# A change to a kernel

A Trainium2 kernel in raw Bass. Each change is traced through the code before it is run; then its result is given, and at the end why.

## The inputs

From the reference program:

~~~python
D_MODEL = 1024
BATCH = 1
SEQ = 512
DEPTH = 1
GRID_W = 64
HEAD_DIM_A = 128
N_Q_HEADS_A = 8
N_KV_HEADS_A = 2
ROPE_THETA = 10000.0
Q_BLOCK = 128
HEAD_DIM_B = 64
N_HEADS_PER_DIL = 4
DIL_PAIRS = ((128, 1), (512, 4), (2048, 16))
N_HEADS_B = N_HEADS_PER_DIL * len(DIL_PAIRS)
BAND_BLOCK = 64
N_REL_BUCKETS = 32
REL_MAX_DIST = 1024
D_FF = 4 * D_MODEL
D_PLE = 256
NORM_EPS = 1e-6
NEG_INF = -1e30
SPLIT_SIZES = (
    N_Q_HEADS_A * HEAD_DIM_A,
    N_KV_HEADS_A * HEAD_DIM_A,
    N_KV_HEADS_A * HEAD_DIM_A,
    N_HEADS_B * HEAD_DIM_B,
    N_HEADS_B * HEAD_DIM_B,
    N_HEADS_B * HEAD_DIM_B,
    D_MODEL,
    D_MODEL,
)
D_IN_PROJ = sum(SPLIT_SIZES)
MEM_LEN = 256
RET_HEADS = 4
RET_HEAD_DIM = 128
RET_WIDTH = RET_HEADS * RET_HEAD_DIM
DIFF_HEADS = 4
DIFF_HALF_DIM = 64
DIFF_V_DIM = 2 * DIFF_HALF_DIM
DIFF_WIDTH = DIFF_HEADS * DIFF_V_DIM
MIX_WIDTH = RET_WIDTH + DIFF_WIDTH
IN_COLS = 4 * RET_WIDTH + 3 * DIFF_WIDTH
MEM_HEADS = 4
D_FF_2 = 2816
EPS = 1e-6
def setup_inputs(seed=0):
    out = dict(first_inputs(seed))
    for name, value in second_inputs(seed + 1).items():
        if name != "x":
            out[name + "_2"] = value
    return out
def setup_inputs(seed=0):
    import zlib
    import numpy as np
    out = dict(_drawn_inputs(seed))
    spreads = {}
    factors = {'norm_mix_g': 6.079,
     'b_gate': 8.0,
     'q_norm_g': 8.0,
     'k_norm_g': 8.0,
     'norm_ple_g': 7.14,
     'norm_ffn1_2': 5.686,
     'ret_norm_2': 8.0,
     'diff_q_norm_2': 8.0,
     'diff_k_norm_2': 8.0,
     'diff_norm_2': 8.0,
     'norm_mem_q_2': 8.0,
     'norm_mem_kv_2': 8.0,
     'mem_q_norm_2': 8.0,
     'mem_k_norm_2': 8.0,
     'norm_ffn2_2': 8.0,
     'norm_out_2': 2.88}
    for name, (base, spread) in spreads.items():
        noise = np.random.default_rng([zlib.crc32(name.encode()), seed]).standard_normal(out[name].shape)
        drawn = base * np.exp(spread * noise) if base else spread * noise
        out[name] = __import__('jax').numpy.asarray(drawn.astype(out[name].dtype))
    for name, factor in factors.items():
        out[name] = (out[name] * factor).astype(out[name].dtype)
    return out
~~~

## The kernel

This version passes the check below. Parts that the changes do not touch are left out, as marked.

~~~python
import math
from contextlib import ExitStack
import concourse.bass as bass
import concourse.mybir as mybir
import numpy as np
P = 128
SEQ = 512
D = 1024
KT = D // P
F32 = mybir.dt.float32
F32R = mybir.dt.float32r
ALU = mybir.AluOpType
# ... lines 13 to 24 left out
STAGES = [
    ("b_proj", 18, 18), ("a_proj", 12, 12), ("gates", 16, 16), ("out_b", 2, 8), ("out_a", 8, 8), ("out", 8, 8),
# ... lines 27 to 32 left out
U0, G0 = {}, {}
_u = _g = 0
for _name, _units, _outs in STAGES:
    U0[_name], G0[_name] = _u, _g
# ... lines 37 to 39 left out
RAW = 6
assert UNITS % RAW == 0
STATS = (["x0", "k0", "k1"] + [f"q{h}" for h in range(HEADS_A)] + ["mlp", "ple", "f1", "fin", "mix", "mem"])
# ... lines 43 to 50 left out
RESIDUALS = {tag: i for i, tag in enumerate(["x0", "out", "ff2b", "ple_gate", "f1out_b", "mix_out", "mem_o", "f2out_b"])}
# ... lines 52 to 57 left out
for _name, _n in [("norm_mix_g", 8), ("norm_mlp_g", 8), ("norm_ple_g", 8), ("norm_ffn1_2", 8), ("norm_mix_2", 8),
# ... lines 59 to 70 left out
def counted(value):
    return max(value, 0) if isinstance(value, int) else value
def build(nc, wstream, xT, pT, memT, gains, mats, rope, hot, relb, decay, alibi, out):
    with ExitStack() as ctx:
        def sem(name):
            return ctx.enter_context(nc.semaphore(name))
        def sb(stack, name, shape, dt=F32):
            return stack.enter_context(nc.sbuf_tensor(name, shape, dt))
# ... lines 79 to 89 left out
        h1_hi = sb(ctx, "h1_hi", [P, KT, SEQ], F32R)
        h1_lo = sb(ctx, "h1_lo", [P, KT, SEQ], F32R)
        w_raw = sb(ctx, "w_raw", [P, RAW, KT, P])
        w_hi = sb(ctx, "w_hi", [P, 2, KT, P], F32R)
        w_lo = sb(ctx, "w_lo", [P, 2, KT, P], F32R)
        rstd = sb(ctx, "rstd", [P, SEQ])
        hr = sb(ctx, "hr", [P, SEQ])
        ssum = sb(ctx, "ssum", [P, SEQ])
# ... lines 98 to 100 left out
        with ExitStack() as first:
            btmp = sb(first, "btmp", [P, 16 * SEQ])
# ... lines 103 to 116 left out
        def g_col(name, i=0):
            c = GAINS[name]
            return gain[:, c + i:c + i + 1]
# ... lines 120 to 135 left out
        cos_t, sin_t = blk(btmp, 14), blk(btmp, 15)
        def v_raw(i):
            return blk(btmp, i)
        pS = [btmp[:, 6 * SEQ + 768 * j:6 * SEQ + 768 * (j + 1)] for j in range(2)]
        pT_b = [btmp[:, 9 * SEQ + 768 * j:9 * SEQ + 768 * (j + 1)] for j in range(2)]
        osb = [btmp[:, 12 * SEQ + 256 * j:12 * SEQ + 256 * (j + 1)] for j in range(2)]
        brow = btmp[0:4, 13 * SEQ:13 * SEQ + N_HOT]
# ... lines 143 to 147 left out
        alibi_s = btmp[:, 12 * SEQ:16 * SEQ].rearrange("p (h c) -> p h c", h=4)
        mem_raw = ar2[:, 12:16, :].rearrange("p a b -> p (a b)").rearrange("p (k t) -> p k t", k=KT)
        pt_2 = ar2[:, 0:4, :]
        rstd_mem = ar2[:, 30, MEM:2 * MEM]
        mem_k = ar2[:, 4:8, :].rearrange("p a b -> p (a b)").rearrange("p (k t) -> p k t", k=KT)
        mv_tok = ar2[:, 8:12, :].rearrange("p a b -> p (a b)").rearrange("p (k t) -> p k t", k=2)
        acc_t = ctx.enter_context(nc.psum_tensor("acc", [P, 2, SEQ], F32))
        sc_t = ctx.enter_context(nc.psum_tensor("sc", [P, 2, SEQ], F32))
        tp_t = ctx.enter_context(nc.psum_tensor("tp", [P, 2, SEQ], F32))
        ob = ctx.enter_context(nc.psum_tensor("ob", [P, SEQ], F32))
        st = ctx.enter_context(nc.psum_tensor("st", [P, SEQ], F32))
        acc = [acc_t[:, b, :] for b in range(2)]
        sc = [sc_t[:, b, :] for b in range(2)]
        tp = [tp_t[:, b, :] for b in range(2)]
        sc_w = sc_t[:].rearrange("p a b -> p (a b)")
        tp_w = tp_t[:].rearrange("p a b -> p (a b)")
        row_d = nc.dram_tensor("bias_rows", [4, N_HOT], F32).ap()
# ... lines 165 to 175 stand in the diff
        hr_used = sem("hr_used")
        S = {}
        def s(name):
            if name not in S:
                S[name] = sem(name)
            return S[name]
        scores, row_max, probs = sem("scores"), sem("row_max"), sem("probs")
        row_inv, turned, turned_copy = sem("row_inv"), sem("turned"), sem("turned_copy")
        h_hi, h_lo, h_sq, h_sum = sem("h_hi"), sem("h_lo"), sem("h_sq"), sem("h_sum")
        hid_hi_done, hid_lo_done = sem("hid_hi_done"), sem("hid_lo_done")
        pair_silu, pair_mul = sem("pair_silu"), sem("pair_mul")
        def blocks0(tag):
            return KT * RESIDUALS[tag]
        def sums0(tag):
            return (KT + 1) * RESIDUALS[tag]
        STATQ_HR = [q for q in STATS if q not in ("x0", "mlp", "ple", "f1", "mix", "mem", "memq", "f2", "out")]
        HRI = {q: i for i, q in enumerate(STATQ_HR)}
        def unit(pe, u, slot, dst, xh, xl, n_k=KT, start=True, stop=True, ready=None, k0=0, k1=KT, used=1):
            for half in range(2):
                ks = [k for k in range(4 * half, 4 * half + 4) if k < n_k and k0 <= k < k1]
                if not ks:
                    continue
                pe.wait_ge(w_split, 2 * u + half + 1)
                for k in ks:
                    if ready is not None and ready[1] + k > 0:
                        pe.wait_ge(ready[0], ready[1] + k)
                    first, last = start and k == 0, stop and k == n_k - 1
                    nc.tensor.matmul(dst, w_hi[:, slot, k, :], xh[:, k, :], start=first, stop=False)
                    nc.tensor.matmul(dst, w_hi[:, slot, k, :], xl[:, k, :], start=False, stop=False)
                    done = nc.tensor.matmul(dst, w_lo[:, slot, k, :], xh[:, k, :], start=False, stop=last)
                if k == min(4 * half + 3, n_k - 1) and used:
                    done.then_inc(w_used, used)
        def out1(pe, stage, n, b, xh, xl, n_k=KT, ready=None, width=SEQ):
            pe.wait_ge(acc_read, counted(G0[stage] + n - 1))
            unit(pe, U0[stage] + n, b, acc[b][:, 0:width], xh, xl, n_k=n_k, ready=ready)
        def part(pe, stage, n, k0, k1, used, ready):
            pe.wait_ge(acc_read, G0[stage] + n - 1)
            unit(pe, U0[stage] + n, n, acc[n], h2_hi, h2_lo, ready=ready, k0=k0, k1=k1, used=used)
        def out_loop(pe, stage, n0, n1, xh, xl, n_k=KT, width=SEQ):
            with pe.Fori(n0 // 2, n1 // 2) as i:
                for b in range(2):
                    pe.wait_ge(acc_read, counted(2 * i + (G0[stage] + b - 1)))
                    unit(pe, 2 * i + (U0[stage] + b), b, acc[b][:, 0:width], xh, xl, n_k=n_k)
        def out2(pe, stage, xh, xl, first_ready):
            pe.wait_ge(acc_read, counted(G0[stage] - 1))
            for j in range(2):
                unit(pe, U0[stage] + j, j, acc[0], xh[:, 8 * j:8 * j + 8, :], xl[:, 8 * j:8 * j + 8, :],
                     start=j == 0, stop=j == 1, ready=(hid_lo_done, first_ready + 8 * j + 1))
            pe.wait_ge(acc_read, G0[stage])
            for j in range(2):
                unit(pe, U0[stage] + 2 + j, j, acc[1], xh[:, 8 * j:8 * j + 8, :], xl[:, 8 * j:8 * j + 8, :],
                     start=j == 0, stop=j == 1)
            with pe.Fori(1, 4) as i:
                for b in range(2):
                    pe.wait_ge(acc_read, counted(2 * i + (G0[stage] + b - 1)))
                    for j in range(2):
                        unit(pe, 4 * i + (U0[stage] + 2 * b + j), j, acc[b], xh[:, 8 * j:8 * j + 8, :],
                             xl[:, 8 * j:8 * j + 8, :], start=j == 0, stop=j == 1)
        def stat_pe(pe, name, parts, waits, lhs=None, width=SEQ):
            q = STAT[name]
            pe.wait_ge(stat_v, q)
            for semaphore, value in waits:
                pe.wait_ge(semaphore, value)
            for j, part in enumerate(parts):
                m = nc.tensor.matmul(st[:, 0:width], ones if lhs is None else lhs, part,
                                     start=j == 0, stop=j == len(parts) - 1)
            m.then_inc(stat_sum, 1)
        def stat_act(act, name, dst, n, width=SEQ, total=None, eps="eps", ready=None):
            q = STAT[name]
            total = st if total is None else total
            act.wait_ge(*((stat_sum, q + 1) if ready is None else ready))
            if name in HRI:
                act.wait_ge(hr_used, HRI[name])
            nc.scalar.activation(dst, total[:, 0:width], ACT.Ln, bias=g_col(eps), scale=1.0 / n).then_inc(stat_ln, 1)
            act.wait_ge(stat_ln, q + 1)
            nc.scalar.activation(dst, dst, ACT.Exp, scale=-0.5).then_inc(stat_exp, 1)
            act.wait_ge(stat_exp, q + 1)
            act.wait_ge(stat_rstd, q)
            nc.scalar.activation(vb[:, 0:width], dst, ACT.Square).then_inc(stat_sq, 1)
            act.wait_ge(stat_sq, q + 1)
            nc.scalar.activation(dst, dst, ACT.Identity, scale=-0.5 / n).then_inc(stat_half, 1)
        def stat_v_dve(dve, name, n, width=SEQ, total=None, eps=EPS):
            total = st if total is None else total
            dve.wait_ge(stat_sq, STAT[name] + 1)
            nc.vector.scalar_tensor_tensor(vb[:, 0:width], total[:, 0:width], n * eps, vb[:, 0:width], ALU.add, ALU.mult).then_inc(stat_v, 1)
        def stat_newton_dve(dve, name, dst, n, width=SEQ):
# ... lines 262 to 264 left out
            nc.vector.scalar_tensor_tensor(dst, vb[:, 0:width], -3.0 * n, dst, ALU.add, ALU.mult).then_inc(stat_rstd, 1)
# ... lines 266 to 271 left out
        def split_act(act, tag, n, b, hi, gname, src_wait):
            act.wait_ge(*src_wait)
            act.nop(nofuse=True)
            if hi is not None:
                nc.scalar.activation(hi[:, n, :], x[:, n, :], ACT.Identity, scale=gain[:, GAINS[gname] + n:GAINS[gname] + n + 1] if isinstance(n, int) else gain[:, bass.ds(n + GAINS[gname], 1)]).then_inc(h_hi, 1)
            act.wait_ge(h_sum, counted(n + sums0(tag)))
            act.nop(nofuse=True)
            nc.scalar.activation(sq[:, b, :], x[:, n, :], ACT.Square).then_inc(h_sq, 1)
        def split_dve(dve, tag, n, b, hi, lo, gname):
            if hi is not None:
                dve.wait_ge(h_hi, n + (blocks0(tag) + 1))
                nc.vector.scalar_tensor_tensor(lo[:, n, :], x[:, n, :], gain[:, GAINS[gname] + n:GAINS[gname] + n + 1] if isinstance(n, int) else gain[:, bass.ds(n + GAINS[gname], 1)],
                                               hi[:, n, :].bitcast(F32), ALU.mult, ALU.subtract).then_inc(h_lo, 1)
            dve.wait_ge(h_sq, n + (blocks0(tag) + 1))
            dve.wait_ge(h_sum, n + (sums0(tag) + 1))
            nc.vector.tensor_tensor(ssum[:], ssum[:], sq[:, b, :], ALU.add).then_inc(h_sum, 1)
        def residual_act(act, stage, hi, gname):
            with act.Fori(0, 4) as i:
                for b in range(2):
                    n = 2 * i + b
                    split_act(act, stage, n, b, hi, gname, (acc_read, 2 * i + (G0[stage] + b + 1)))
        def residual_dve(dve, stage, coef, per_out, hi, lo, gname):
            nc.vector.memset(ssum[:], 0.0).then_inc(h_sum, 1)
            with dve.Fori(0, 4) as i:
                for b in range(2):
                    n = 2 * i + b
                    dve.wait_ge(w_used, 4 * per_out * i + 2 * (U0[stage] + per_out * (b + 1)))
                    nc.vector.scalar_tensor_tensor(x[:, n, :], acc[b], coef, x[:, n, :], ALU.mult, ALU.add).then_inc(acc_read, 1)
                    split_dve(dve, stage, n, b, hi, lo, gname)
        def partial_dve(dve, stage, coef, per_out):
            with dve.Fori(0, 4) as i:
                for b in range(2):
                    n = 2 * i + b
                    dve.wait_ge(w_used, 4 * per_out * i + 2 * (U0[stage] + per_out * (b + 1)))
                    nc.vector.scalar_tensor_tensor(x[:, n, :], acc[b], coef, x[:, n, :], ALU.mult, ALU.add).then_inc(acc_read, 1)
        def scaled_dve(dve, stage, n0, n1, dst, coef=None):
            with dve.Fori(n0 // 2, n1 // 2) as i:
                for b in range(2):
                    n = 2 * i + b
                    dve.wait_ge(w_used, 4 * i + 2 * (U0[stage] + b + 1))
                    if coef is None:
                        nc.vector.tensor_tensor(dst(n), acc[b], rstd[:], ALU.mult).then_inc(acc_read, 1)
                    else:
                        nc.vector.scalar_tensor_tensor(dst(n), acc[b], coef, rstd[:], ALU.mult, ALU.mult).then_inc(acc_read, 1)
        def scaled1(dve, stage, n, dst, r=None, width=SEQ):
            dve.wait_ge(w_used, 2 * (U0[stage] + n + 1))
            nc.vector.tensor_tensor(dst, acc[n % 2][:, 0:width], rstd[:] if r is None else r, ALU.mult).then_inc(acc_read, 1)
        def normed_pe(pe, stage, stat, src_tag, xh, xl, total, n_loop0=2):
            out1(pe, stage, 0, 0, xh, xl, ready=(h_lo, blocks0(src_tag) + 1))
            stat_pe(pe, stat, [ssum[:]], [(h_sum, sums0(src_tag) + KT + 1)])
            out1(pe, stage, 1, 1, xh, xl)
            if total > 2:
                out_loop(pe, stage, 2, total, xh, xl)
        def v_of(c, t):
            raw = v_raw(c)
# ... lines 327 to 352 left out
        def mixer_b_pe(pe):
# ... lines 354 to 366 left out
            pe.wait_ge(acc_read, G0["b_proj"] + 6)
# ... lines 368 to 372 left out
            pe.wait_ge(acc_read, G0["b_proj"] + 18)
# ... lines 374 to 397 left out
        def mixer_b_act(act):
            for c in range(6):
                act.wait_ge(s("b_vtr"), c + 1)
                nc.scalar.copy(vb_tok[:, c // 2, :, (c % 2) * P:(c % 2 + 1) * P],
                               tp[c % 2].rearrange("p (t c) -> p t c", t=4)).then_inc(s("b_v"), 1)
# ... lines 403 to 422 left out
        def mixer_b_dve(dve):
            def scored(st_):
# ... lines 425 to 429 left out
                nc.vector.tensor_tensor_reduce(pS[st_ % 2][:, 0:512], sc_w[:, 0:512], bias0[:, i, 3 - r:3 - r + SEQ], 1.0,
                                               LOWEST, ALU.add, ALU.max, mx[:, 0:1]).then_inc(s("b_tt0"), 1)
                nc.vector.tensor_tensor_reduce(pS[st_ % 2][:, 512:768], sc_w[:, 512:768], bias12[:, i, :], 1.0,
                                               LOWEST, ALU.add, ALU.max, mx[:, 1:2]).then_inc(s("b_tt"), 1)
# ... lines 434 to 470 left out
        def rope_sq_act(act, j):
# ... lines 472 to 474 left out
            nc.scalar.activation(sq[:, j % 2, :], z_a(item(j)), ACT.Square).then_inc(s("a_sq"), 1)
        def rope_dve(dve, j):
# ... lines 477 to 479 left out
            nc.vector.scalar_tensor_tensor(tmp[:, 0, :], z_a(item(j)), g_col(g), cos_t, ALU.mult, ALU.mult).then_inc(s("a_t1"), 1)
            dve.wait_ge(s("a_rot"), j + 1)
            nc.vector.scalar_tensor_tensor(tmp[:, 1, :], st[:], g_col(gr), sin_t, ALU.mult, ALU.mult).then_inc(s("a_rot_used"), 1)
            dve.wait_ge(s("a_t1"), j + 1)
            dve.wait_ge(s("a_rot_used"), j + 1)
            nc.vector.tensor_tensor(tmp[:, 2, :], tmp[:, 0, :], tmp[:, 1, :], ALU.add).then_inc(s("a_t2"), 1)
# ... lines 486 to 544 left out
        def mixer_a_act(act):
# ... lines 546 to 552 left out
            def copy_pt(h, qt):
# ... lines 554 to 556 left out
                nc.scalar.copy(pt_a[:, :, qt * P:(qt + 1) * P], tp[m % 2].rearrange("p (t c) -> p t c", t=QT)).then_inc(turned_copy, 1)
            def high(h):
                act.wait_ge(s("a_pv"), h + 1)
                nc.scalar.copy(h2_hi[:, h, :], ob[:]).then_inc(s("a_hi"), 1)
            for h in range(HEADS_A):
# ... lines 562 to 565 left out
                else:
                    for c in range(2):
                        act.wait_ge(s("a_vtr"), c + 1)
                        nc.scalar.copy(va_tok[:, :, c * P:(c + 1) * P], tp[c].rearrange("p (t c) -> p t c", t=4)).then_inc(s("a_v"), 1)
# ... lines 570 to 584 left out
        def mixer_a_dve(dve):
# ... lines 586 to 595 left out
            def low(h):
                dve.wait_ge(s("a_hi"), h + 1)
                nc.vector.tensor_tensor(h2_lo[:, h, :], ob[:], h2_hi[:, h, :].bitcast(F32), ALU.subtract).then_inc(s("a_lo"), 1)
# ... lines 599 to 615 left out
            for c in range(2):
                dve.wait_ge(s("m_obhi"), c + 1)
                nc.vector.tensor_tensor(h1_lo[:, c, :], ob_T[:, c, :], h1_hi[:, c, :].bitcast(F32), ALU.subtract).then_inc(s("m_oblo"), 1)
            low(HEADS_A - 1)
        def merge_pe(pe):
            pe.wait_ge(s("m_oblo"), 2)
            for n in range(8):
                u, half, first = U0["out_b"] + n // 4, (n // 2) % 2, 4 * ((n // 2) % 2) + 2 * (n % 2)
                pe.wait_ge(acc_read, counted(G0["out_b"] + n - 1))
                if n % 2 == 0:
                    pe.wait_ge(w_split, 2 * u + half + 1)
# ... lines 627 to 630 left out
                m.then_inc(w_used if n % 2 else s("ob_even"), 1)
# ... lines 632 to 634 left out
        def merge_act(act):
            act.wait_ge(acc_read, G0["gates"] + 16)
            for n in range(8, 16):
                nc.scalar.activation(gate_z(n), gate_z(n), ACT.Sigmoid, bias=g_col("b_gate", n)).then_inc(s("m_gb"), 1)
            for n in range(8):
                nc.scalar.activation(gate_z(n), gate_z(n), ACT.Sigmoid, bias=g_col("b_gate", n)).then_inc(s("m_ga"), 1)
# ... lines 641 to 644 left out
        def merge_dve(dve):
            for n in range(8):
                if n % 2:
                    dve.wait_ge(w_used, 2 * U0["out_b"] + n // 2 + 1)
# ... lines 649 to 651 left out
                nc.vector.tensor_tensor(gate_z(8 + n), acc[n % 2], gate_z(8 + n), ALU.mult).then_inc(acc_read, 1)
            for n in range(8):
                dve.wait_ge(w_used, 2 * (U0["out_a"] + n + 1))
                dve.wait_ge(s("m_ga"), n + 1)
                dve.wait_ge(s("m_sum"), n)
                nc.vector.tensor_tensor(tmp[:, 2, :], acc[n % 2], gate_z(n), ALU.mult).then_inc(acc_read, 1)
                dve.wait_ge(acc_read, G0["out_a"] + n + 1)
                dve.wait_ge(s("m_lo"), counted(n - 1))
                nc.vector.tensor_tensor(tmp[:, n % 2, :], tmp[:, 2, :], gate_z(8 + n), ALU.add).then_inc(s("m_sum"), 1)
                dve.wait_ge(s("m_hi"), n + 1)
                dve.wait_ge(s("m_sum"), n + 1)
                nc.vector.tensor_tensor(h1_lo[:, n, :], tmp[:, n % 2, :], h1_hi[:, n, :].bitcast(F32), ALU.subtract).then_inc(s("m_lo"), 1)
        def relu2_act(act, tag, n):
            with act.Fori(0, n // 2) as i:
                for b in range(2):
# ... lines 667 to 670 left out
                    nc.scalar.activation(sq[:, b, :], tmp[:, b, :], ACT.Square).then_inc(s("relu_sq"), 1)
                    act.wait_ge(s("relu_sq"), 2 * i + (HIDDEN0[tag] + b + 1))
                    act.nop(nofuse=True)
                    nc.scalar.copy(hid_hi[:, bass.ds(2 * i + b, 1), :], sq[:, b:b + 1, :]).then_inc(hid_hi_done, 1)
        def relu2_dve(dve, tag, n):
            with dve.Fori(0, n // 2) as i:
                for b in range(2):
                    dve.wait_ge(w_used, 4 * i + 2 * (U0[tag] + b + 1))
                    nc.vector.scalar_tensor_tensor(tmp[:, b, :], acc[b], 0.0, rstd[:], ALU.max, ALU.mult).then_inc(acc_read, 1)
                    dve.wait_ge(hid_hi_done, 2 * i + (HIDDEN0[tag] + b + 1))
                    nc.vector.tensor_tensor(hid_lo[:, bass.ds(2 * i + b, 1), :], sq[:, b:b + 1, :],
                                            hid_hi[:, bass.ds(2 * i + b, 1), :].bitcast(F32), ALU.subtract).then_inc(hid_lo_done, 1)
# ... lines 683 to 685 left out
        def ple_pe(pe):
            pe.wait_ge(s("p_lo"), 2)
            for n in range(KT):
                pe.wait_ge(s("p_x"), counted(n - 1))
                for j in range(2 + KT):
# ... lines 691 to 696 left out
                    else:
# ... lines 698 to 700 left out
                        if n == 0:
                            pe.wait_ge(h_lo, blocks0("ff2b") + 1 + k)
# ... lines 703 to 705 left out
                    if pos % 4 == 3:
                        m.then_inc(w_used, 1)
# ... lines 708 to 717 left out
        def p_split_dve(dve):
            for c in range(2):
                dve.wait_ge(s("p_hi"), c + 1)
                nc.vector.tensor_tensor(p_lo[:, c, :], tmp[:, c, :], p_hi[:, c, :].bitcast(F32), ALU.subtract).then_inc(s("p_lo"), 1)
        def ple_act(act):
            stat_act(act, "ple", rstd[:], D)
            for n in range(KT):
# ... lines 725 to 727 left out
                act.wait_ge(h_lo, blocks0("ple_gate") + n)
                nc.scalar.activation(tp[0], x[:, n, :], ACT.Identity, scale=gain2[:, n:n + 1]).then_inc(s("p_xg"), 1)
# ... lines 730 to 845 left out
        def d_norm_dve(dve, j):
            z = a2((dq0, dk0)[j % 2] + j // 2)
            stat_newton_dve(dve, d_stat_name(j), hr[:], 64)
            nc.vector.scalar_tensor_tensor(z, z, g_col(("dq", "dk")[j % 2]), hr[:], ALU.mult, ALU.mult).then_inc(s("d_qk"), 1)
# ... lines 850 to 852 left out
        def d_scored_dve(dve, h, qt, m):
# ... lines 854 to 860 left out
            nc.vector.tensor_tensor_reduce(p_d[m][(e // 2) % 2][:, 0:w], sc[m][:, 0:w], alibi_s[:, h, SEQ - w:SEQ], 1.0,
                                           -LOWEST, ALU.add, ALU.min, mx[:, e % 8:e % 8 + 1]).then_inc(row_max, 1)
        def retention_pe(pe):
# ... lines 864 to 875 left out
            for h in range(4):
# ... lines 877 to 899 left out
                nc.tensor.matmul(tp[0], ones, tmp[:, 0, :], start=True, stop=True).then_inc(s("r_mu"), 1)
# ... lines 901 to 905 left out
        def ret_low_dve(dve, h):
            dve.wait_ge(s("r_hi"), h + 1)
            dve.wait_ge(s("r_m"), h + 1)
            nc.vector.tensor_tensor(h2_lo[:, h, :], tmp[:, 2, :], h2_hi[:, h, :].bitcast(F32), ALU.subtract).then_inc(s("r_lo"), 1)
        def retention_act(act):
            for h in range(4):
                act.wait_ge(s("r_vtr"), h + 1)
                nc.scalar.copy(a2(rv0 + h), tp[h % 2]).then_inc(s("r_v"), 1)
            def dsq(j):
# ... lines 915 to 917 left out
                nc.scalar.activation(sq[:, j % 2, :], a2((dq0, dk0)[j % 2] + j // 2), ACT.Square).then_inc(s("d_sq"), 1)
            for h in range(4):
# ... lines 920 to 928 left out
                nc.scalar.activation(ssum[:], tmp[:, 1, :], ACT.Square).then_inc(s("r_sq"), 1)
# ... lines 930 to 933 left out
        def retention_dve(dve):
# ... lines 935 to 946 left out
            for h in range(4):
# ... lines 948 to 956 left out
                nc.vector.tensor_copy(tmp[:, 0, :], ob[:]).then_inc(s("r_o"), 1)
# ... lines 958 to 961 left out
                nc.vector.scalar_tensor_tensor(tmp[:, 1, :], tp[0], -1.0 / 128, tmp[:, 0, :], ALU.mult, ALU.add).then_inc(s("r_xc"), 1)
# ... lines 963 to 975 left out
                nc.vector.scalar_tensor_tensor(tmp[:, 0, :], tmp[:, 1, :], g_col("ret"), hr[:], ALU.mult, ALU.mult).then_inc(s("r_y"), 1)
# ... lines 977 to 983 left out
        def mem_in_act(act):
# ... lines 985 to 988 left out
            for n in range(8):
                act.wait_ge(s("mem_sum"), n)
                nc.scalar.activation(sq[:, n % 2, 0:MEM], mem_raw[:, n, :], ACT.Square).then_inc(s("mem_sq"), 1)
# ... lines 992 to 1004 left out
        def ret_proj_dve(dve):
            nc.vector.memset(ssum[:, 0:MEM], 0.0).then_inc(s("mem_sum"), 1)
            for u in range(12):
                scaled1(dve, "ret_proj", u, a2(dv0 + u) if u < 4 else a2(u - 4))
                if 1 <= u <= 4:
                    for n in range(2 * u - 2, 2 * u):
                        dve.wait_ge(s("mem_sq"), n + 1)
                        dve.wait_ge(s("mem_sum"), n + 1)
                        nc.vector.tensor_tensor(ssum[:, 0:MEM], ssum[:, 0:MEM], sq[:, n % 2, 0:MEM], ALU.add).then_inc(s("mem_sum"), 1)
# ... lines 1014 to 1019 left out
                if u >= 8:
                    for n in range(2 * u - 16, 2 * u - 14):
                        dve.wait_ge(s("mem_hi"), n + 1)
                        nc.vector.tensor_tensor(mem_lo[:, n, :], mem_raw[:, n, :], mem_hi[:, n, :].bitcast(F32),
                                                ALU.subtract).then_inc(s("mem_lo"), 1)
# ... lines 1025 to 1032 left out
        def mem_v_unit(pe, j):
            u, slot = U0["mem_v"] + j, j % 2
            for half in range(2):
                k = 2 * (j % 4) + half
                pe.wait_ge(w_split, 2 * u + half + 1)
# ... lines 1038 to 1045 left out
                done.then_inc(w_used, 1)
# ... lines 1047 to 1091 left out
        def diff_act(act):
# ... lines 1093 to 1099 left out
            def inv(h, qt):
# ... lines 1101 to 1103 left out
                nc.scalar.activation(p0, p0, ACT.Identity, scale=rl[:, e % 8:e % 8 + 1]).then_inc(s("d_p0"), 1)
            def copy_pt(h, qt):
# ... lines 1106 to 1108 left out
                nc.scalar.copy(pt_2[:, 0:qt + 1, qt * P:(qt + 1) * P],
                               tp[e % 2][:, 0:(qt + 1) * P].rearrange("p (t c) -> p t c", c=P)).then_inc(turned_copy, 1)
            def o_copy(h):
                act.wait_ge(s("d_pv"), h + 1)
                act.wait_ge(s("d_y"), h)
                nc.scalar.copy(tmp[:, 0, :], ob[:]).then_inc(s("d_o"), 1)
            def o_sq(h):
                act.wait_ge(s("d_o"), h + 1)
                nc.scalar.activation(sq[:, h % 2, :], tmp[:, 0, :], ACT.Square).then_inc(s("d_osq"), 1)
            def k_sq(h):
# ... lines 1119 to 1123 left out
                nc.scalar.activation(tmp[:, 2, :].rearrange("p (b t) -> p b t", b=2), mem_k[:, 2 * h:2 * h + 2, :],
                                     ACT.Square).then_inc(s("mk_sq"), 1)
# ... lines 1126 to 1131 left out
            def v_copy(c):
                act.wait_ge(w_used, 2 * (U0["mem_v"] + 4 * c + 4))
                for t in range(2):
                    nc.scalar.copy(mv_tok[:, t, c * SEQ:(c + 1) * SEQ], acc[t]).then_inc(acc_read, 1)
# ... lines 1136 to 1165 left out
        def diff_dve(dve):
# ... lines 1167 to 1174 left out
            def combine(h, qt):
# ... lines 1176 to 1180 left out
                nc.vector.scalar_tensor_tensor(p0, p1, rl[:, k + 1:k + 2], p0, ALU.mult, ALU.add).then_inc(s("d_a"), 1)
            def k_norm(h):
                stat_dve(dve, f"mk{h}", hr[:, 0:MEM], 256, MEM)
                for c in range(2):
                    z = mem_k[:, 2 * h + c, :]
                    nc.vector.scalar_tensor_tensor(z, z, g_col("mk", c), hr[:, 0:MEM], ALU.mult, ALU.mult).then_inc(s("mk_done"), 1)
                dve.wait_ge(s("mk_done"), 2 * h + 2)
                dve.sem_inc(hr_used, 1)
            def o_norm(h):
# ... lines 1190 to 1192 left out
                nc.vector.scalar_tensor_tensor(tmp[:, 1, :], tmp[:, 0, :], g_col("do"), hr[:], ALU.mult, ALU.mult).then_inc(s("d_y"), 1)
# ... lines 1194 to 1196 left out
                nc.vector.tensor_tensor(h2_lo[:, 4 + h, :], tmp[:, 1, :], h2_hi[:, 4 + h, :].bitcast(F32), ALU.subtract).then_inc(s("d_lo"), 1)
            for tile in range(4 * QT):
# ... lines 1199 to 1206 left out
                if tile < 8:
                    dve.wait_ge(w_used, 2 * (U0["mem_k"] + tile + 1))
                    nc.vector.tensor_copy(mem_k[:, tile, :], acc[tile % 2][:, 0:MEM]).then_inc(acc_read, 1)
# ... lines 1210 to 1234 left out
        def mix_out_dve(dve):
            nc.vector.memset(ssum[:], 0.0).then_inc(h_sum, 1)
            dve.wait_ge(acc_read, G0["mix_out"])
            for n in range(8):
                dve.wait_ge(w_used, 2 * (U0["mix_out"] + n + 1))
                nc.vector.tensor_tensor(x[:, n, :], acc[n % 2], x[:, n, :], ALU.add).then_inc(acc_read, 1)
                split_dve(dve, "mix_out", n, n % 2, h1_hi, h1_lo, "norm_mem_q_2")
        def mem_pe(pe):
# ... lines 1243 to 1258 left out
            def turn(h, qt):
# ... lines 1260 to 1262 left out
                for kt in range(2):
                    t = nc.tensor.transpose(tp[m % 2][:, kt * P:(kt + 1) * P], a2(28 + m % 2)[:, kt * P:(kt + 1) * P], ident)
                t.then_inc(turned, 1)
            o_bank = (ob, st)
# ... lines 1267 to 1278 left out
            out1(pe, "mem_q", 2, 0, h1_hi, h1_lo)
            score(0, 0)
            score(0, 1)
            for h in range(4):
                if 2 * h + 3 < 8:
                    out1(pe, "mem_q", 2 * h + 3, 1, h1_hi, h1_lo)
# ... lines 1285 to 1292 left out
                if 2 * h + 4 < 8:
                    out1(pe, "mem_q", 2 * h + 4, 0, h1_hi, h1_lo)
                elif h == 2:
# ... lines 1296 to 1308 left out
            out_loop(pe, "mem_o", 2, 8, h2_hi, h2_lo)
        def mem_act(act):
            stat_act(act, "memq", rstd[:], D)
            def q_sq(n):
# ... lines 1313 to 1315 left out
                nc.scalar.activation(sq[:, n % 2, :], a2(12 + n), ACT.Square).then_inc(s("mq_sq"), 1)
# ... lines 1317 to 1322 left out
            def copy_pt(h, qt):
# ... lines 1324 to 1326 left out
                nc.scalar.copy(pt_2[:, 0:2, qt * P:(qt + 1) * P], tp[m % 2][:, 0:MEM].rearrange("p (t c) -> p t c", t=2)).then_inc(turned_copy, 1)
            def high(h, c):
                act.wait_ge(s("n_pv"), 2 * h + c + 1)
                nc.scalar.copy(h2_hi[:, 2 * h + c, :], (ob, st)[c][:]).then_inc(s("n_hi"), 1)
            q_sq(0)
            q_sq(1)
            stat_act(act, "mq0", hr[:], 256)
            exp(0, 0)
            exp(0, 1)
            for h in range(4):
# ... lines 1337 to 1343 left out
                if h < 3:
                    stat_act(act, f"mq{h + 1}", hr[:], 256)
# ... lines 1346 to 1353 left out
        def mem_dve(dve):
            stat_dve(dve, "memq", rstd[:], D)
            def q_norm(h):
                stat_dve(dve, f"mq{h}", hr[:], 256)
                for c in range(2):
                    z = a2(12 + 2 * h + c)
                    nc.vector.scalar_tensor_tensor(z, z, g_col("mq", c), hr[:], ALU.mult, ALU.mult).then_inc(s("mq_done"), 1)
# ... lines 1361 to 1373 left out
            def low(h, c):
                dve.wait_ge(s("n_hi"), 2 * h + c + 1)
                nc.vector.tensor_tensor(h2_lo[:, 2 * h + c, :], (ob, st)[c][:], h2_hi[:, 2 * h + c, :].bitcast(F32), ALU.subtract).then_inc(s("n_lo"), 1)
# ... lines 1377 to 1386 left out
                    scaled1(dve, "mem_q", 2 * h + 3, a2(12 + 2 * h + 3))
                top(h, 2)
                top(h, 3)
                norm(h, 2)
                norm(h, 3)
                if h < 3:
                    q_norm(h + 1)
                if 2 * h + 4 < 8:
                    scaled1(dve, "mem_q", 2 * h + 4, a2(12 + 2 * h + 4))
                if h < 3:
                    top(h + 1, 0)
                    top(h + 1, 1)
                low(h, 0)
                low(h, 1)
            residual_dve(dve, "mem_o", 1.0, 1, h1_hi, h1_lo, "norm_ffn2_2")
        block = ctx.enter_context(nc.Block())
# ... lines 1403 to 1414 stand in the diff
            for j in range(4, RAW):
                sp.dma_start(w_raw[:, j], wstream[j]).then_inc(w_landed[j], 16)
            with sp.Fori(1, UNITS // RAW) as i:
                for j in range(RAW):
                    sp.wait_ge(w_split, 2 * RAW * i + 2 * (j - RAW) + 2)
                    sp.dma_start(w_raw[:, j], wstream[RAW * i + j]).then_inc(w_landed[j], 16)
            for n in range(KT):
                sp.wait_ge(s("y_done"), n + 1)
                sp.dma_start(out[:, n, :], x[:, n, :]).then_inc(s("stored"), 16)
            sp.wait_ge(s("stored"), 16 * KT)
        def split_unit(pool, i, j):
# ... lines 1426 to 1433 stand in the diff
                nc.gpsimd.tensor_scalar(w_hi[:, slot, ks, :], w_raw[:, raw, ks, :], 1.0, 0.0, ALU.mult, ALU.add).then_inc(w_rounded, 1)
                pool.wait_ge(w_rounded, 2 * RAW * i + 2 * j + half + 1)
                nc.gpsimd.tensor_tensor(w_lo[:, slot, ks, :], w_raw[:, raw, ks, :], w_hi[:, slot, ks, :].bitcast(F32),
                                        ALU.subtract).then_inc(w_split, 1)
        @block.gpsimd
        def _(pool):
            for j in range(RAW):
                split_unit(pool, 0, j)
            with pool.Fori(1, UNITS // RAW) as i:
                for j in range(RAW):
                    split_unit(pool, i, j)
# ... lines 1445 to 1464 stand in the diff
            pe.wait_ge(s("lam_exp"), 1)
            mixer_b_pe(pe)
            mixer_a_pe(pe)
            merge_pe(pe)
            out1(pe, "out", 0, 0, h1_hi, h1_lo, ready=(s("m_lo"), 1))
            out1(pe, "out", 1, 1, h1_hi, h1_lo)
            out_loop(pe, "out", 2, 8, h1_hi, h1_lo)
            normed_pe(pe, "ff1a", "mlp", "out", h2_hi, h2_lo, 16)
            out2(pe, "ff2a", hid_hi, hid_lo, HIDDEN0["ff1a"])
            out_loop(pe, "ff1b", 0, 16, h2_hi, h2_lo)
            out2(pe, "ff2b", hid_hi, hid_lo, HIDDEN0["ff1b"])
            ple_pe(pe)
            swiglu_pe(pe, "f1", "ple_gate", "f1", h2_hi, h2_lo)
            ret_proj_pe(pe)
            retention_pe(pe)
            pe.wait_ge(s("mem_lo"), 8)
            diff_pe(pe)
            mix_out_pe(pe)
            mem_pe(pe)
            swiglu_pe(pe, "f2", "mem_o", "f2", h1_hi, h1_lo)
            stat_pe(pe, "out", [ssum[:]], [(h_sum, sums0("f2out_b") + KT + 1)])
        @block.scalar
        def _(act):
            ln_exp_tables()
# ... lines 1489 to 1504 stand in the diff
            act.wait_ge(s("row_copied"), 4)
            act.dma_start(row_d, brow).then_inc(s("row_out"), 16)
            act.wait_ge(s("row_out"), 16)
            act.dma_start(btmp[:, 14 * SEQ:16 * SEQ], rope).then_inc(s("rope_in"), 16)
            for h in range(4):
                act.dma_start(skew0_d[h], bass.AP(row_d.tensor, h * N_HOT, [[0, P], [1, ROW0]])).then_inc(s("rows_rep"), 16)
                act.dma_start(skew1_d[h].rearrange("g p n -> p g n"),
                              bass.AP(row_d.tensor, h * N_HOT + ROW0, [[0, P], [ROW1, 2], [1, ROW1]])).then_inc(s("rows_rep"), 16)
            act.wait_ge(s("rows_rep"), 16 * 8)
            for h in range(4):
                act.dma_start(bias0[:, h, :], bass.AP(skew0_d, h * P * ROW0 + 508, [[SKEW0, P], [1, W_BIAS0]])).then_inc(s("bias_in"), 16)
                for g in range(2):
                    act.dma_start(bias12[:, h, g * P:(g + 1) * P],
                                  bass.AP(skew1_d, (2 * h + g) * P * ROW1 + P - 1, [[SKEW1, P], [1, P]])).then_inc(s("bias_in"), 16)
            act.wait_ge(s("lam_sum"), 1)
# ... lines 1520 to 1524 left out
            stat_act(act, "mlp", rstd[:], D)
# ... lines 1526 to 1531 left out
            stat_act(act, "mix", rstd[:], D)
# ... lines 1533 to 1538 left out
            stat_act(act, "out", rstd[:], D)
        @block.vector
        def _(dve):
            nc.vector.memset(relb_s[32:33, :], 1.0).then_inc(s("relb_one"), 1)
            nc.vector.memset(ssum[:], 0.0).then_inc(h_sum, 1)
            for count in (hid_lo_done, pair_mul):
                dve.sem_inc(count, 1)
            dve.wait_ge(gain_in, 16)
            c = GAINS["lam"]
            f = GAINS["final"]
            f1 = GAINS["norm_ffn1_2"]
            nc.vector.tensor_tensor(gain2[:], gain[:, f:f + KT], gain[:, f1:f1 + KT], ALU.mult).then_inc(s("gain2_done"), 1)
            for name, cols, scale in (("q_g", 2, HD_A ** -0.5), ("dq", 1, -(64 ** -0.5)), ("mq", 2, 256 ** -0.5),
                                      ("do", 1, 1.0 - LAM_INIT)):
                col = GAINS[name]
                nc.vector.tensor_scalar(gain[:, col:col + cols], gain[:, col:col + cols], scale, None,
# ... lines 1555 to 1569 stand in the diff
            nc.vector.tensor_tensor(lam_t[:, 2:3], lam_t[:, 1:2], lam_t[:, 0:1], ALU.subtract).then_inc(s("lam_diff"), 1)
            dve.wait_ge(s("lam_diff"), 1)
            nc.vector.tensor_scalar(lam_t[:, 3:4], lam_t[:, 2:3], LAM_INIT, None, ALU.subtract).then_inc(s("lam_ready"), 1)
            mixer_b_dve(dve)
            mixer_a_dve(dve)
            merge_dve(dve)
            residual_dve(dve, "out", 1.0, 1, h2_hi, h2_lo, "norm_mlp_g")
            stat_dve(dve, "mlp", rstd[:], D)
            relu2_dve(dve, "ff1a", 16)
            partial_dve(dve, "ff2a", 1.0, 2)
            relu2_dve(dve, "ff1b", 16)
            p_split_dve(dve)
            residual_dve(dve, "ff2b", 1.0, 2, h1_hi, h1_lo, "norm_ple_g")
            ple_dve(dve)
            swiglu_dve(dve, "f1", "f1", h1_hi, h1_lo, "norm_mix_2")
            stat_dve(dve, "mix", rstd[:], D)
# ... lines 1586 to 1591 left out
            stat_dve(dve, "out", rstd[:], D)
            for n in range(KT):
                nc.vector.scalar_tensor_tensor(x[:, n, :], x[:, n, :], g_col("norm_out_2", n), rstd[:], ALU.mult, ALU.mult).then_inc(s("y_done"), 1)
# ... lines 1595 to 1671 left out
def weight_stream(v):
# ... lines 1673 to 1684 left out
    for half in range(2):
        u = fill(dst, u, v["w_ff1"][0][:, 2048 * half:2048 * half + 2048])
        u = fill_long(dst, u, v["w_ff2"][0][2048 * half:2048 * half + 2048])
# ... lines 1688 to 1766 left out
~~~

## The check

Each version is built for the chip and then run in the instruction-level simulator with its race detector on. The run must end, and the outputs must be finite and agree with the reference within bounds. A version can fail by a data race, a semaphore race, a deadlock, NaN or inf, wrong values, a read of memory that it has not written, or a refusal by the build. The simulator fills memory that was never written with NaN and refuses most reads of bytes that still belong to an earlier tile. The race detector takes semaphore waits and drains, with what follows from them, as order. Queue order serves between TensorE's matmuls and transposes, except in the row-tile case below; on another engine it does not order a compute instruction's write after an earlier compute instruction's read, whatever the distance. It also counts as data races, when nothing orders them, two engines on one PSUM bank and 32-partition quadrant, reads included; two matmuls from different row tiles of one tiling mode into one bank and quadrant; and two Pool instructions in which different Q7 cores both read or both write the same 16 partitions, the cores being counted from each operand's start partition. A wait on an engine's compute instruction covers its earlier compute instructions. Most reads of SBUF or PSUM bytes last written under another tensor's name are refused, padding included.

## Change 1, to the kernel above

~~~diff
--- before.py
+++ after.py
@@ -165,11 +165,12 @@
         skew0_d = nc.dram_tensor("bias_skew0", [4, P, ROW0], F32)
         skew1_d = nc.dram_tensor("bias_skew1", [4, 2, P, ROW1], F32)
         w_landed = [sem(f"w_landed{i}") for i in range(RAW)]
+        w_first = sem("w_first")
         w_rounded = sem("w_rounded")
         w_split = sem("w_split")
         w_used = sem("w_used")
         acc_read = sem("acc_read")
-        x_in = [sem(f"x_in{i}") for i in range(4)]
+        x_in = [sem(f"x_in{i}") for i in range(KT)]
         gain_in, mat_in, hot_in, relb_in = sem("gain_in"), sem("mat_in"), sem("hot_in"), sem("relb_in")
         stat_sum, stat_v, stat_ln, stat_exp = sem("stat_sum"), sem("stat_v"), sem("stat_ln"), sem("stat_exp")
         stat_sq, stat_half, stat_rstd = sem("stat_sq"), sem("stat_half"), sem("stat_rstd")
@@ -1403,12 +1404,16 @@
         @block.sync
         def _(sp):
             sp.dma_start(gain[:], gains).then_inc(gain_in, 16)
-            sp.dma_start(w_raw[:, 0], wstream[0]).then_inc(w_landed[0], 16)
-            for j in range(4):
-                sp.dma_start(x[:, 2 * j:2 * j + 2, :], xT[:, 2 * j:2 * j + 2, :]).then_inc(x_in[j], 16)
+            sp.dma_start(w_raw[:, 0, 0:4, :], wstream[0][:, 0:4, :]).then_inc(w_first, 16)
+            for n in range(2):
+                sp.dma_start(x[:, n, :], xT[:, n, :]).then_inc(x_in[n], 16)
+            sp.dma_start(w_raw[:, 0, 4:8, :], wstream[0][:, 4:8, :]).then_inc(w_first, 16)
+            for n in range(2, KT):
+                sp.dma_start(x[:, n, :], xT[:, n, :]).then_inc(x_in[n], 16)
+            sp.dma_start(w_raw[:, 1], wstream[1]).then_inc(w_landed[1], 16)
             sp.dma_start(mat_a[:], mats[:, 0:2, :]).then_inc(mat_in, 16)
             sp.dma_start(mat_b[:], mats[:, 2:4, :]).then_inc(mat_in, 16)
-            for j in range(1, 4):
+            for j in range(2, 4):
                 sp.dma_start(w_raw[:, j], wstream[j]).then_inc(w_landed[j], 16)
             sp.dma_start(hot_s, hot).then_inc(hot_in, 16)
             sp.dma_start(relb_s[0:32, :], relb).then_inc(relb_in, 16)
@@ -1426,8 +1431,11 @@
             raw, slot = j, j % 2
             for half in range(2):
                 ks = slice(4 * half, 4 * half + 4)
-                if half == 0:
-                    pool.wait_ge(w_landed[raw], 16 * i + 16)
+                if raw == 0 and isinstance(i, int):
+                    pool.wait_ge(w_first, 16 * half + 16)
+                    pool.nop(nofuse=True)
+                elif half == 0:
+                    pool.wait_ge(w_landed[raw], 16 * i + (16 if raw else 0))
                     pool.nop(nofuse=True)
                 pool.wait_ge(w_used, counted(2 * RAW * i + 2 * j + half - 3))
                 pool.nop(nofuse=True)
@@ -1445,20 +1453,22 @@
         @block.tensor
         def _(pe):
             out1(pe, "b_proj", 0, 0, h1_hi, h1_lo, ready=(h_lo, blocks0("x0") + 1))
+            out1(pe, "b_proj", 1, 1, h1_hi, h1_lo)
+            pe.wait_ge(mat_in, 32)
+            stat_pe(pe, "x0", [ssum[:]], [(h_sum, sums0("x0") + KT + 1)])
+            unit(pe, U0["b_proj"] + 2, 0, tp[0], h1_hi, h1_lo)
             pe.wait_ge(s("relb_one"), 1)
             pe.wait_ge(relb_in, 16)
             pe.wait_ge(hot_in, 16)
             for j in range(2):
                 nc.tensor.matmul(sc[j][0:4, :], relb_s[:, 0:4], hot_s[:, j * SEQ:(j + 1) * SEQ], start=True, stop=True).then_inc(s("row_made"), 1)
-            pe.wait_ge(mat_in, 32)
-            stat_pe(pe, "x0", [ssum[:]], [(h_sum, sums0("x0") + KT + 1)])
+            out1(pe, "b_proj", 3, 1, h1_hi, h1_lo)
             pe.wait_ge(s("row_copied"), 2)
             for g in range(2):
                 m = nc.tensor.matmul(sc[g][0:4, 0:ROW1], relb_s[:, 4 + 4 * g:8 + 4 * g],
                                      hot_s[:, ROW0 + g * ROW1:ROW0 + (g + 1) * ROW1], start=True, stop=True)
             m.then_inc(s("row_made"), 1)
-            out1(pe, "b_proj", 1, 1, h1_hi, h1_lo)
-            out_loop(pe, "b_proj", 2, 18, h1_hi, h1_lo)
+            out_loop(pe, "b_proj", 4, 18, h1_hi, h1_lo)
             pe.wait_ge(s("row_copied"), 4)
             pe.wait_ge(s("lam_prod"), 1)
             nc.tensor.matmul(sc[1][:, 0:2], ones, lam_t[:, 0:2], start=True, stop=True).then_inc(s("lam_sum"), 1)
@@ -1489,16 +1499,19 @@
             for count in (hid_hi_done, pair_silu, s("relu_sq")):
                 act.sem_inc(count, 1)
             act.wait_ge(gain_in, 16)
-            for n in range(KT):
-                act.wait_ge(x_in[n // 2], 16)
-                nc.scalar.activation(h1_hi[:, n, :], x[:, n, :], ACT.Identity, scale=g_col("norm_mix_g", n)).then_inc(h_hi, 1)
-            for n in range(KT):
-                split_act(act, "x0", n, n % 2, None, None, (x_in[n // 2], 16))
+            sq_x = [tp[1], ob[:]]
+            for n in range(KT + 1):
+                if n < KT:
+                    act.wait_ge(x_in[n], 16)
+                    nc.scalar.activation(h1_hi[:, n, :], x[:, n, :], ACT.Identity, scale=g_col("norm_mix_g", n)).then_inc(h_hi, 1)
+                if n:
+                    act.wait_ge(h_sum, n - 1)
+                    nc.scalar.activation(sq_x[(n - 1) % 2], x[:, n - 1, :], ACT.Square).then_inc(h_sq, 1)
+            stat_act(act, "x0", rstd[:], D)
             act.wait_ge(s("row_made"), 1)
             nc.scalar.copy(brow[:, 0:SEQ], sc[0][0:4, :]).then_inc(s("row_copied"), 1)
             act.wait_ge(s("row_made"), 2)
             nc.scalar.copy(brow[:, SEQ:2 * SEQ], sc[1][0:4, :]).then_inc(s("row_copied"), 1)
-            stat_act(act, "x0", rstd[:], D)
             act.wait_ge(s("row_made"), 3)
             for g in range(2):
                 nc.scalar.copy(brow[:, ROW0 + g * ROW1:ROW0 + (g + 1) * ROW1], sc[g][0:4, 0:ROW1]).then_inc(s("row_copied"), 1)
@@ -1555,15 +1568,21 @@
                                         ALU.mult).then_inc(s("gain_scaled"), 1)
             dve.wait_ge(s("gain_scaled"), 4)
             nc.vector.tensor_tensor(lam_t[:, 0:2], gain[:, c:c + 2], gain[:, c + 2:c + 4], ALU.mult).then_inc(s("lam_prod"), 1)
-            for n in range(KT):
-                dve.wait_ge(h_hi, n + 1)
-                nc.vector.scalar_tensor_tensor(h1_lo[:, n, :], x[:, n, :], g_col("norm_mix_g", n), h1_hi[:, n, :].bitcast(F32),
-                                               ALU.mult, ALU.subtract).then_inc(h_lo, 1)
-            for n in range(KT):
-                split_dve(dve, "x0", n, n % 2, None, None, None)
+            sq_x = [tp[1], ob[:]]
+            for n in range(KT + 1):
+                if n < KT:
+                    dve.wait_ge(h_hi, n + 1)
+                    nc.vector.scalar_tensor_tensor(h1_lo[:, n, :], x[:, n, :], g_col("norm_mix_g", n), h1_hi[:, n, :].bitcast(F32),
+                                                   ALU.mult, ALU.subtract).then_inc(h_lo, 1)
+                if n:
+                    dve.wait_ge(h_sq, n)
+                    dve.wait_ge(h_sum, n)
+                    nc.vector.tensor_tensor(ssum[:], sq_x[(n - 1) % 2], ssum[:], ALU.add).then_inc(h_sum, 1)
             stat_dve(dve, "x0", rstd[:], D)
-            dve.wait_ge(s("row_out"), 16)
-            scaled_dve(dve, "b_proj", 0, 6, lambda n: btmp[:, bass.ds(n * SEQ, SEQ)])
+            for n in range(4):
+                dve.wait_ge(w_used, 2 * (U0["b_proj"] + n + 1))
+                nc.vector.tensor_tensor(v_raw(n), tp[0] if n == 2 else acc[n % 2], rstd[:], ALU.mult).then_inc(acc_read, 1)
+            scaled_dve(dve, "b_proj", 4, 6, lambda n: btmp[:, bass.ds(n * SEQ, SEQ)])
             scaled_dve(dve, "b_proj", 6, 12, lambda n: ar[:, bass.ds(n * SEQ + 8 * SEQ, SEQ)], coef=HD_B ** -0.5)
             scaled_dve(dve, "b_proj", 12, 18, lambda n: ar[:, bass.ds(n * SEQ + 8 * SEQ, SEQ)])
             dve.wait_ge(s("lam_exp"), 1)
~~~

### Trace

1. The diff, hunk by hunk.
   - Semaphores: new `w_first`; `x_in` grows from 4 to 8.
   - SP: weight unit 0 loads as two half DMAs, both counting on `w_first`; x loads per block; unit 1 loads earlier.
   - Pool: static unit 0 waits on `w_first` per half; raw slot 0 in the loop waits `16 * i`.
   - PE: `b_proj` 1, the x0 statistic and unit 2 (into `tp[0]`) come before the row matmuls; unit 3 comes between the two row groups; the loop starts at 4.
   - ACT: splitting and squaring are interleaved, squares go to `tp[1]` and `ob`, and the x0 statistic moves ahead of the row copies.
   - DVE: the same interleaving; the `row_out` wait is removed; outputs 0 to 3 are unrolled, with n=2 read from `tp[0]`.

2. The x loads. SP puts 16 on each of `x_in[0]`..`x_in[7]` once, and ACT waits `x_in[n], 16` before reading block n. For n=0, n=4 and n=7 the awaited DMA is exactly the one that wrote the block. DVE reads block n after `h_hi >= n+1`, which follows ACT's wait. The loads close there. Five more semaphores are requested; the total cannot be formed, since many names are in left-out lines.

3. Unit 0's weights. SP issues `w_raw[:, 0, 0:4, :]` with `.then_inc(w_first, 16)`, then two x blocks, then `w_raw[:, 0, 4:8, :]` with `.then_inc(w_first, 16)`. No SP wait stands between them, so both can be in flight. Pool's half 0 waits `w_first, 16 * 0 + 16` = 16, then reads `w_raw[:, 0, 0:4]`. Can that 16 be made of anything but the first DMA's increments?

4. The Trainium skill's DMA page says that a copy runs over up to 16 SDMA engines, each posting its own +1 when its share lands, and that nothing orders the engines against each other. Here both copies have 128 partitions outermost, so each uses 16 engines. Suppose engines 0 to 14 have finished their share of the first DMA (15), engine 15 lags, and engine 0 has finished its share of the second DMA (+1). The count is 16, the wait passes, and engine 15's eight partitions of chunks 0 to 3 are still stale. The same page warns of exactly this for two DMAs in flight on one semaphore.

5. Does another line order the second DMA after Pool's wait? The DMAs between them are the x blocks, issued without waits. Pool's `w_used` wait is `counted(-3)` = 0 for half 0. Nothing makes SP wait for the first 16. Issue order on SP is not completion order. So `wait_ge(w_first, 16)` can be met by increments of either DMA: a semaphore race present in the program structure. The half 1 wait for 32 needs every increment, so it is sound alone, but it comes after the first read.

6. Comparison with the other shared counts. `mat_in` is waited at 32 after two DMAs, `rows_rep` at 128 after eight, `stored` at 128 after eight: all are full totals. The printed weight stream kept one semaphore per raw slot. `w_first` at 16 is an intermediate value.

7. Loop refills of slot 0. For i=1, SP's `w_landed[0]` rises from 0 to 16 and Pool waits `16 * 1 + 0` = 16; at i=2 both are 32. SP's refill waits `w_split` for that slot's last split, and Pool consumes one refill before the next. For slots 1 to 5 the wait stays `16 * i + 16`. This counting is right.

8. Squares in PSUM. Let m = n-1. ACT waits `h_sum >= m` and writes `sq_x[m % 2]`; DVE waits `h_sq >= m+1` and `h_sum >= m+1`. The memset gives 1 and sum m raises the count to m+2. At m=0 ACT writes `tp[1]` freely. At m=2 it waits 2, so sum 0 has read `tp[1]`. At m=7 it waits 7, so sum 5 has read `ob`. The two buffers are separate banks, fp32, and DVE's add has only one PSUM input. The final `h_sum` is 9, which `stat_pe` awaits.

9. Does PE touch those banks meanwhile? Unit 2 writes `tp[0]`, a different 2 KiB bank from `tp[1]`. Units 0 and 1 use `acc`, the statistic uses `st`, the rows use `sc`. No shared bank appears here. Later transposes into `tp` have waits partly left out; the printed `acc_read` wait for 6 covers DVE's n=2 read if it precedes them.

10. Accumulator reuse. Unit 1 waits 0; unit 3 waits `acc_read >= 2`, so n=1 has left `acc[1]`. The loop's first trip, i=2, waits 3 for `acc[0]`, last read at n=0, then 4 for `acc[1]`, freed by n=3. At i=8 the waits are 15 and 16. DVE's waits 2, 4, 6, 8 match `w_used` rising twice per unit. Unit 2 uses weight slot 0, the slot Pool split it into.

11. Deadlock. PE's unit 3 needs two DVE reads, which need x0's rstd. Its `stat_pe` is already issued and ACT now runs `stat_act` before waiting `row_made`. The row copies follow, then `row_made` 3, then the loop. `lam_sum` arrives after unit 17, which needs nothing from ACT's later DMAs. No cycle is visible.

12. The removed `row_out` wait. DVE now writes `v_raw(0..3)`, columns 0 to 2047 of `btmp`, without waiting for the row work. `brow` starts at 13 * 512 = 6656, so it is clear of them. `hot_s` is a view whose base is in left-out lines, and PE reads it after unit 2 and after unit 3. Overlap cannot be decided from the printed lines. Writes for n >= 4 follow `w_used` of units issued after both row groups, so those are ordered.

13. Ranking. The intermediate wait on `w_first` comes at Pool's first instruction, and the ambiguity holds on every schedule, because no edge separates the second DMA from the wait. The stale read in step 4 is its consequence, and the `hot_s` question stays undecided. The forecast is a semaphore race on `w_first`.

Verdict before the run: it fails with a semaphore race (chance of passing: 6 in 100).

### Result

The version failed with a semaphore race.

~~~text
SemaphoreRace: Pool (I-159) waits for semaphore $106 w_first >= 16, which can be met by SP (I-53) (incremented it to 16) and also by SP (I-56) (incremented it to 32): on hardware the wait may pass after either.
~~~

## Trying a fix

Steps 3 to 5 found it: I-159 is Pool's wait for `w_first >= 16`, and I-53 and I-56 are SP's two half loads. Each half needs its own count. `w_landed[0]` can carry the second half without another semaphore, which restores `16 * i + 16` for its refills.

~~~diff
--- before.py
+++ after.py
@@ -1408,5 +1408,5 @@
             for n in range(2):
                 sp.dma_start(x[:, n, :], xT[:, n, :]).then_inc(x_in[n], 16)
-            sp.dma_start(w_raw[:, 0, 4:8, :], wstream[0][:, 4:8, :]).then_inc(w_first, 16)
+            sp.dma_start(w_raw[:, 0, 4:8, :], wstream[0][:, 4:8, :]).then_inc(w_landed[0], 16)
             for n in range(2, KT):
                 sp.dma_start(x[:, n, :], xT[:, n, :]).then_inc(x_in[n], 16)
@@ -1433,8 +1433,8 @@
                 ks = slice(4 * half, 4 * half + 4)
                 if raw == 0 and isinstance(i, int):
-                    pool.wait_ge(w_first, 16 * half + 16)
+                    pool.wait_ge(w_landed[0] if half else w_first, 16)
                     pool.nop(nofuse=True)
                 elif half == 0:
-                    pool.wait_ge(w_landed[raw], 16 * i + (16 if raw else 0))
+                    pool.wait_ge(w_landed[raw], 16 * i + 16)
                     pool.nop(nofuse=True)
                 pool.wait_ge(w_used, counted(2 * RAW * i + 2 * j + half - 3))
~~~

Each half's wait now counts one DMA only. The first refill of slot 0 waits for `w_split >= 2`, after both static waits, and brings `w_landed[0]` to 32, which Pool awaits at `i = 1`. No semaphore is added. The remaining risk is one the first fault could hide: with the `row_out` wait gone, `hot_s` may share columns with the early `v_raw` writes. Its base is left out, so a pass is likely but not certain. Chance of passing: 77 in 100.

The patched version passed the check.

The pass confirms that two separate counts clear the race, and the simulator raised nothing between `hot_s` and the early `v_raw` writes; the patched version was not run on a chip. The patch cures the fault and keeps the split load and its early first half. It adds no order between the two DMAs. The code shows another place to mend it: a second semaphore for the second half, leaving `w_landed[0]` to the refills.

## Why change 1 failed

The rule is that, where a wait counts a DMA's increments, an increment which it does not count must be ordered after that wait or after the increments that it counts; here the second DMA's increments are ordered after neither. It comes from the race check and, for the chip, from the Trainium skill's DMA page: two DMAs in flight on one semaphore can fill each other's count, and the page reports stale partitions from this pattern on trn2. Here Pool could split stale bytes of unit 0. This kernel's chip behaviour was not run. Before the change, unit 0 came in one DMA on `w_landed[0]`, and SP refilled it only after a wait on `w_split`.

The trace in hindsight. The forecast was right. Step 4 decided it by mixing the increments of two DMAs (15 + 1 = 16), and step 5 closed the escape: SP has no wait between them and `counted(-3)` is 0. The recounts of steps 8 and 10 hold: `h_sum` ends at 1 + 8 = 9; the loop waits are 3 and 4 at i=2, 15 and 16 at i=8. Step 7's count for slot 0, 16 at i=1 and 32 at i=2, held for the failing version; in the patched version it is 32 and 48, because the second half of unit 0 adds the first 16. Step 12 left `hot_s` against `v_raw(0..3)` open because its base is not printed. The patched version keeps those writes and passed, so the simulator found no race there; a chip was not run. Step 9's later transposes also rested on left-out waits, and the same pass covers them in the simulator only.

To carry over. When one load is split into several DMAs so that its parts can be used early, check that no wait takes an intermediate total of a semaphore that two DMAs in flight share; each separately awaited part needs its own semaphore or an ordering wait between the issues.
